# A change to a kernel

A Trainium2 kernel in Tile for eight cores. Each change is traced through the code before it is run; then its result is given, and at the end why.

## The inputs

From the reference program:

~~~python
D_MODEL = 1024
BATCH = 1
SEQ = 512
DEPTH = 1
D_PLE = 256
M_HEADS = 4
M_QK = 128
M_V = 256
M_WIDTH = M_HEADS * M_V
M_CHUNK = 64
CONV_W = 4
A_HEADS = 8
A_DH = 64
A_WIDTH = A_HEADS * A_DH
IDX_HEADS = 8
IDX_DH = 64
TOPK_MAX = 256
Q_BLOCK = 128
REL_BUCKETS = 32
REL_MAX_DIST = 128
D_MIX = M_WIDTH + A_WIDTH
EPS = 1e-6
PROJ_SIZES = [
    M_HEADS * M_QK,
    M_HEADS * M_QK,
    M_WIDTH,
    M_WIDTH,
    M_WIDTH,
    2 * M_HEADS,
    A_WIDTH,
    A_WIDTH,
    A_WIDTH,
    A_WIDTH,
    IDX_HEADS * IDX_DH,
    IDX_DH,
    IDX_HEADS,
]
PROJ_TOTAL = int(sum(PROJ_SIZES))
SPLIT_POINTS = [int(v) for v in np.cumsum(PROJ_SIZES)[:-1]]
kernel_name = "hybrid_mlstm_dsa_parallel_heads"
_drawn_inputs = setup_float32
def setup_float32(seed: int = 0) -> dict:
    key = jax.random.key(0)
    ks = jax.random.split(key, 16)
    f32 = jnp.float32
    x = jax.random.normal(ks[0], (BATCH, SEQ, D_MODEL), f32)
    p = jax.random.normal(ks[1], (DEPTH, BATCH, SEQ, D_PLE), f32)
    w_in = jax.random.normal(ks[2], (DEPTH, D_MODEL, PROJ_TOTAL), f32) * D_MODEL ** -0.5
    i_bias = 0.1 * jax.random.normal(ks[3], (DEPTH, M_HEADS), f32)
    f_bias = jnp.linspace(3.0, 6.0, M_HEADS, dtype=f32)[None] + 0.1 * jax.random.normal(ks[4], (DEPTH, M_HEADS), f32)
    b_gate = jnp.concatenate([i_bias, f_bias], axis=-1)
    conv_w = jax.random.normal(ks[5], (DEPTH, CONV_W, 2 * M_HEADS * M_QK), f32) * CONV_W ** -0.5
    w_out = jax.random.normal(ks[6], (DEPTH, D_MIX, D_MODEL), f32) * D_MIX ** -0.5
    norm_in = 1.0 + 0.1 * jax.random.normal(ks[7], (DEPTH, D_MODEL), f32)
    m_norm = 1.0 + 0.1 * jax.random.normal(ks[8], (DEPTH, M_WIDTH), f32)
    rel_bias = 0.5 * jax.random.normal(ks[9], (REL_BUCKETS, A_HEADS), f32)
    w_ple = jax.random.normal(ks[10], (DEPTH, D_PLE, D_MODEL), f32) * D_PLE ** -0.5
    w_ple_gate = jax.random.normal(ks[11], (DEPTH, D_MODEL, D_MODEL), f32) * D_MODEL ** -0.5
    norm_final = 1.0 + 0.1 * jax.random.normal(ks[12], (D_MODEL,), f32)
    return {"x": x, "p": p, "w_in": w_in, "b_gate": b_gate, "conv_w": conv_w, "w_out": w_out,
            "norm_in": norm_in, "m_norm": m_norm, "rel_bias": rel_bias, "w_ple": w_ple,
            "w_ple_gate": w_ple_gate, "norm_final": norm_final}
def setup_float32(seed=0):
    import zlib
    import numpy as np
    out = dict(_drawn_inputs(seed))
    spreads = {}
    factors = {}
    for name, (base, spread) in spreads.items():
        noise = np.random.default_rng([zlib.crc32(name.encode()), seed]).standard_normal(out[name].shape)
        drawn = base * np.exp(spread * noise) if base else spread * noise
        out[name] = __import__('jax').numpy.asarray(drawn.astype(out[name].dtype))
    for name, factor in factors.items():
        out[name] = (out[name] * factor).astype(out[name].dtype)
    return out
def setup_inputs():
    return {k: jnp.asarray(v).astype(jnp.bfloat16) for k, v in setup_float32(0).items()}
~~~

## The kernel

This version passes the check below. Lines that stand in the diff are not repeated here, as marked.

~~~python
import math
import numpy as np
from concourse import mybir
import concourse.bass as bass
from concourse.libnrt import PhysicalAddress, logical_to_physical_core_id
from concourse.replica_groups import get_cc_xor_peer_info
f32 = mybir.dt.float32
bf = mybir.dt.bfloat16
ALU = mybir.AluOpType
AF = mybir.ActivationFunctionType
AX = mybir.AxisListType
ET = mybir.EngineType
CORES = ("core_a", "core_b", "hbm")
EPS = 1e-6
BIG = 1e30
GRP = [list(range(8))]
def input_shard_spec():
    return {"p": (None, None, CORES, None), "x": (None, CORES, None), "m_norm": (None, CORES)}
def _bf16(a):
    import ml_dtypes
    return np.ascontiguousarray(a.astype(ml_dtypes.bfloat16))
def _constants():
    p = np.arange(128)
    ident = np.eye(128)
    sel = np.zeros((128, 2, 128))
    for j in range(2):
        for m in range(128):
            sel[64 * j + m % 64, j, m] = 1.0
    delta = (p[:, None] % 64 == np.arange(64)[None, :]).astype(np.float64)
    flip = (p[:, None] // 64 == p[None, :] // 64) & (p[:, None] % 64 == 63 - p[None, :] % 64)
    rowsel = np.zeros((128, 8, 128))
    for e in range(8):
        for part in range(3):
            rowsel[part * 8 + e, e, :] = 1.0
    cb = np.concatenate([ident, sel.reshape(128, 256), delta, flip.astype(np.float64)], axis=1)
    tri = (p[:, None] <= p[None, :]).astype(np.float64)
    swap = (p[:, None] == (p[None, :] + 64) % 128).astype(np.float64)
    pair = (p[:, None] % 64 == p[None, :] % 64).astype(np.float64)
    cf = np.concatenate([tri, swap], axis=1).astype(np.float32)
    dist = np.maximum(511 - np.arange(1024), 0)
    lg = np.log(np.maximum(dist, 1).astype(np.float32) / np.float32(16))
    large = 16 + (lg / np.float32(math.log(8.0)) * np.float32(16)).astype(np.int32)
    bucket = np.where(dist < 16, dist, np.minimum(large, 31))
    onehot = (np.arange(32)[:, None] == bucket[None, :]).astype(np.float64)
    half = p // 64
    t = p % 64
    mask = np.zeros((8, 128, 256))
    for c in range(8):
        s = half[:, None] * 256 + np.arange(256)[None, :]
        mask[c] = np.where(s <= (c * 64 + t)[:, None], 0.0, -BIG)
    return _bf16(cb), cf, pair.astype(np.float32), _bf16(onehot), _bf16(mask), _bf16(rowsel[0:24].reshape(24, 1024))
def kernel(tc, ins, outs):
    nc = tc.nc
    V, S, G, T = nc.vector, nc.scalar, nc.gpsimd, nc.tensor
    cb_np, cf_np, pair_np, oh_np, mask_np, rs_np = _constants()
    cb_d = nc.inline_tensor(cb_np, name="k_cb")
    cf_d = nc.inline_tensor(cf_np, name="k_cf")
    pair_d = nc.inline_tensor(pair_np, name="k_pair")
    oh_d = nc.inline_tensor(oh_np, name="k_oh")
    mask_d = nc.inline_tensor(mask_np, name="k_mask")
    rs_d = nc.inline_tensor(rs_np, name="k_rs")
    win = ins["w_in"][0]
    x_d = ins["x"][0]
    with tc.sbuf_pool(name="sb", bufs=1) as sb, \
            tc.sbuf_pool(name="wk", bufs=2) as wk, \
            tc.psum_pool(name="ps", bufs=4) as ps, \
            tc.tile_pool(name="dr", bufs=1, space=bass.MemoryType.DRAM) as drp:
        def mm_tile(shape, dt=f32, name="mm"):
            return ps.tile(shape, dt, name=name, tag="mm", bufs=4)
        def lg_tile(shape, dt=f32, name="lg"):
            return ps.tile(shape, dt, name=name, tag="lg", bufs=4)
        def st(shape, name, dt=bf):
            return sb.tile(shape, dt, name=name)
        def dma(out, in_):
            return nc.sync.dma_start(out=out, in_=in_)
        def wload(tile_ap, off, n):
            return dma(tile_ap, win[:, bass.ds(off, n)].rearrange("(k p) n -> p k n", p=128))
        ikr = st([128, 8, 64], "ikr")
        uT = st([128, 8, 512], "uT")
        uTv = uT[:].rearrange("p k (r t) -> p k r t", r=8)
        qr = st([128, 8, 64], "qr")
        kr = st([128, 9, 512], "kr")
        vr = st([128, 8, 4, 64], "vr")
        azr = st([128, 8, 64], "azr")
        hr = st([128, 8, 2, 64], "hr")
        qkx = st([128, 2, 512], "qkx")
        V.memset(qr[:], 0.0)
        evs = [st([128, 8, 256], "ev%d" % f) for f in range(2)]
        def after(inst, dep):
            tc.add_manual_dep(inst.ins, dep.ins.name, mybir.DependencyInfo(mybir.DependencyClass.Sync, mybir.DependencyReason.DATA), reason="queue order")
        with tc.manual_schedule(engines={ET.PE, ET.Activation, ET.DVE, ET.Pool, ET.SP}), \
# ... lines 92 to 97 stand in the diff
            pair = st([128, 128], "pair", f32)
            dma(pair[:], pair_d[:, :])
            sm8 = st([8, 128], "sm8")
            dma(sm8[:], ins["norm_in"][0].rearrange("(k p) -> k p", p=128))
            cb = st([128, 576], "cb")
            dma(cb[:], cb_d[:, :])
            ident = cb[:, 0:128]
            sel = cb[:, 128:384].rearrange("p (j m) -> p j m", j=2)
            delta = cb[:, 384:448]
            flip = cb[:, 448:576]
            wik = st([128, 8, 72], "wik")
            dma(wik[:], win[:, 6664:6736].rearrange("(k p) n -> p k n", p=128))
            wiq = st([128, 8, 512], "wiq")
            for q in range(2):
                dma(wiq[:, 4 * q:4 * q + 4, :], win[512 * q:512 * q + 512, 6152:6664].rearrange("(k p) n -> p k n", p=128))
            pid = nc.sync.partition_id()
            head = pid // 2
            gpid = nc.gpsimd.partition_id()
            ghead = gpid // 2
            oh = st([32, 576], "oh")
            dma(oh[:], oh_d[:, bass.ds(448 - pid * 64, 576)])
            rb = st([32, 8], "rb")
            dma(rb[:], ins["rel_bias"][:, :])
            maskc = st([128, 256], "maskc")
            dma(maskc[:], mask_d[bass.ds(pid, 1), :, :].rearrange("a p f -> (a p) f"))
# ... lines 123 to 129 stand in the diff
            iqbd = st([128, 4, 2, 64], "iqbd")
            G.memset(iqbd[:], 0.0)
            ones_b = st([128, 128], "ones_b")
            G.memset(ones_b[:], 1.0)
            pad = st([128, 515], "pad")
            G.memset(pad[:, 0:3], 0.0)
            qkscale = st([128, 1], "qkscale", f32)
            G.memset(qkscale[0:64], 0.125)
            G.memset(qkscale[64:128], 1.0)
            c1e18 = st([128, 1], "c1e18", f32)
            G.memset(c1e18[:], 1e-18)
            ones_f = st([128, 128], "ones_f", f32)
            zer = st([128, 512], "zer", f32)
            ssq = st([128, 1], "ssq", f32)
            rstd = st([128, 1], "rstd", f32)
            junk = st([128, 512], "junk")
            S.activation(out=junk[:], in_=x2[:], func=AF.Square, accum_out=ssq[:])
            ssp = mm_tile([128, 1], name="ssp")
            T.matmul(ssp[:], lhsT=pair[:], rhs=ssq[:], start=True, stop=True)
            gp = mm_tile([128, 8], bf, name="gp")
            T.transpose(gp[:], sm8[:, :], cb[0:8, 0:8])
            gcol = st([128, 8], "gcol", f32)
            V.tensor_scalar(out=rstd[:], in0=ssp[:], scalar1=1.0 / 1024, scalar2=EPS, op0=ALU.mult, op1=ALU.add)
            G.tensor_tensor(out=rstd[:], in0=rstd[:], in1=mhalf[:], op=ALU.pow)
            V.tensor_copy(gcol[:], gp[:])
            uo = st([128, 512], "uo")
            V.tensor_scalar(out=uo[:], in0=x2[:], scalar1=rstd[:], scalar2=None, op0=ALU.mult)
            tp = mm_tile([128, 4, 2, 64], bf, name="tp")
            for c in range(4):
                T.transpose(tp[:, c, :, :].rearrange("p a b -> p (a b)"), uo[:, 128 * c:128 * c + 128], ident)
            uTo = st([128, 8, 64], "uTo")
            V.tensor_tensor(out=uTo[:].rearrange("p (d c) t -> p d c t", d=2), in0=tp[:].rearrange("p c d t -> p d c t"),
                            in1=gcol[:].rearrange("p (d c) -> p d c", d=2).unsqueeze(3).broadcast_to([128, 2, 4, 64]), op=ALU.mult)
            ikp = mm_tile([128, 64], name="ikp")
            for k in range(8):
                for d in range(2):
                    T.matmul(ikp[64 * d:64 * d + 64, :], lhsT=wik[:, k, 0:64], rhs=uTo[:, k, :], start=k == 0, stop=k == 7)
            iko = st([128, 64], "iko")
# ... lines 168 to 174 stand in the diff
            for j in range(4):
                for k in range(8):
                    T.matmul(iqp[:, j, :], lhsT=wiq[:, k, 128 * j:128 * j + 128], rhs=uTo[:, k, :], start=k == 0, stop=k == 7)
            iwp = mm_tile([128, 4], name="iwp")
            for k in range(8):
                for d in range(2):
                    T.matmul(iwp[64 * d:64 * d + 64, :], lhsT=uTo[:, k, :], rhs=wik[:, k, 64 + d::2], start=k == 0, stop=k == 7)
            S.activation(out=iqbd[0:64, :, 0, :], in_=iqp[0:64], func=AF.Copy)
            V.tensor_copy(iqbd[64:128, :, 1, :], iqp[64:128])
            iws = st([128, 4], "iws", f32)
            V.tensor_scalar(out=iws[:], in0=iwp[:], scalar1=float(64 ** -0.5 * 8 ** -0.5), scalar2=None, op0=ALU.mult)
            wsel = st([128, 4, 64], "wsel")
            V.tensor_tensor(out=wsel[:], in0=delta.unsqueeze(1).broadcast_to([128, 4, 64]), in1=iws[:].unsqueeze(2).broadcast_to([128, 4, 64]), op=ALU.mult)
            bsb = st([8, 576], "bsb")
            for d in range(2):
# ... lines 190 to 207 stand in the diff
            rsl = st([24, 8, 128], "rsl")
# ... lines 209 to 236 stand in the diff
                T.matmul(qk[:], lhsT=iqbd[:, j, :, :], rhs=ikr[:], start=True, stop=True)
                if j % 2 == 0:
                    S.activation(out=rel[:, j, :], in_=qk[:], func=AF.Relu)
                else:
                    V.tensor_scalar(out=rel[:, j, :], in0=qk[:], scalar1=0.0, scalar2=None, op0=ALU.max)
            scp = mm_tile([128, 256], name="scp")
            for j in range(4):
                for hf in range(2):
                    T.matmul(scp[64 * hf:64 * hf + 64, :], lhsT=wsel[:, j, :], rhs=rel[:, j, 256 * hf:256 * hf + 256], start=j == 0, stop=j == 3)
            sc0 = st([128, 256], "sc0", f32)
            V.tensor_tensor(out=sc0[:], in0=scp[:], in1=maskc[:], op=ALU.add)
            L = st([128, 128], "L", f32)
            scw = st([128, 256], "scw", f32)
            def topk(r0, r1):
                for r in range(r0, r1):
                    src = sc0 if r == 0 else scw
                    V.max(out=L[:, 8 * r:8 * r + 8], in_=src[:])
                    if r < 15:
                        V.match_replace(out=scw[:], in_to_replace=L[:, 8 * r:8 * r + 8], in_values=src[:], imm_value=-3e38)
            def proj(w, name, m=128):
                pt = mm_tile([m, 512], name=name)
                for k in range(8):
                    T.matmul(pt[:], lhsT=w[:, k, :], rhs=uT[:, k, :], start=k == 0, stop=k == 7)
                return pt
            G.memset(ones_f[:], 1.0)
            G.memset(zer[:], 0.0)
            p2 = proj(w2, "p2")
            qkT = st([128, 512], "qkT")
            S.activation(out=qkT[:], in_=p2[:], func=AF.Copy, scale=qkscale[:])
            qs = qkT[0:64, :].rearrange("p (s f) -> p s f", s=8)
            for arm in tc.SwitchCoreId([ET.Pool], n=128):
                par = arm.logical & 1
# ... lines 269 to 329 stand in the diff
            res = st([128, 2, 8], "res", f32)
            G.tensor_copy(parts[:, 0, :], abv)
            G.tensor_tensor(out=res[:, 0, :], in0=abv, in1=parts[:, 0, :], op=ALU.subtract)
# ... lines 333 to 376 stand in the diff
                lg = lg_tile([128, 512], name="lg")
                T.matmul(lg[:], lhsT=qr[:, 2 * j:2 * j + 2, :], rhs=kr[:, 2 * j + 1, :], start=True, stop=False, skip_group_check=True)
                T.matmul(lg[:], lhsT=flip, rhs=bias[:, j, :], start=False, stop=True, skip_group_check=True)
                lgs.append(lg)
            PT = st([128, 4, 512], "PT")
            sts = []
            def stmm(i):
                w = 512 - 128 * i
                stt = mm_tile([128, 512], name="st")
                T.matmul(stt[:, 0:w], lhsT=km[:, 128 * i:128 * i + 128], rhs=qm[:, 128 * i:512], start=True, stop=True)
                sts.append(stt)
# ... lines 388 to 401 stand in the diff
            V.tensor_copy(mrg[:, 128:129], lsw[:, 127:128])
            thr = st([128, 1], "thr", f32)
            V.tensor_reduce(out=thr[:], in_=mrg[:], axis=AX.X, op=ALU.max)
# ... lines 405 to 422 stand in the diff
            feat = st([128, 12, 64], "feat")
            Ps = []
            hold = {}
            def soft(j):
                lgm = wk.tile([128, 512], f32, name="lgm", bufs=3)
                nmx = wk.tile([128, 1], f32, name="nmx", bufs=4)
                V.tensor_tensor_reduce(out=lgm[:], in0=lgs[j][:], in1=mkf[:], scale=-1.0, scalar=3e38, op0=ALU.add, op1=ALU.min, accum_out=nmx[:])
                P = wk.tile([128, 512], bf, name="P", bufs=4)
                sm = wk.tile([128, 1], f32, name="sm", bufs=4)
                S.activation(out=P[:], in_=lgm[:], func=AF.Exp, scale=-1.0, bias=nmx[:], accum_out=sm[:])
                Ps.append((P, sm))
            def scale(j):
                P, sm = Ps[j]
                V.reciprocal(out=sm[:], in_=sm[:])
                V.tensor_scalar(out=P[:], in0=P[:], scalar1=sm[:], scalar2=None, op0=ALU.mult)
            def transp(j):
                P, sm = Ps[j]
                pt_ = mm_tile([128, 4, 128], bf, name="ptp2")
                for c in range(4):
# ... lines 442 to 448 stand in the diff
                    V.tensor_copy(pts[:], hold[j][:])
                hold[j] = pts
            def av(j):
                for d in range(2):
                    h = 2 * j + d
# ... lines 454 to 496 stand in the diff
            evac(3, V)
            av(2)
            pT = st([128, 2, 64], "pT")
            ptp = mm_tile([128, 2, 64], bf, name="ptp")
            for k in range(2):
                T.transpose(ptp[:, k, :], po[:, 128 * k:128 * k + 128], cb[0:64, 0:64])
            S.activation(out=pT[:], in_=ptp[:], func=AF.Copy)
            av(3)
            hN = lg_tile([128, 512], name="hN")
            T.matmul(hN[:], lhsT=ident, rhs=x2[:], start=True, stop=False, skip_group_check=True)
# ... lines 507 to 512 stand in the diff
                    T.matmul(ssm[:, h, :], lhsT=ones_b[:], rhs=hr[:, 2 * h + e, 1, :], start=e == 0, stop=e == 1)
            rsm = st([128, 4, 64], "rsm", f32)
            S.activation(out=rsm[:], in_=ssm[:], func=AF.Ln, scale=1.0 / 256, bias=c1e18[:])
            S.activation(out=rsm[:], in_=rsm[:], func=AF.Exp, scale=-0.5)
            S.preload_act_table_set("exp_and_others")
# ... lines 518 to 534 stand in the diff
            hTp = mm_tile([128, 4, 2, 64], bf, name="hTp")
            hT = st([128, 8, 64], "hT")
            for c in range(4):
                T.transpose(hTp[:, c, :, :].rearrange("p a b -> p (a b)"), hb[:, 128 * c:128 * c + 128], ident)
            for e in range(2):
                o_ = hT[:].rearrange("p (d c) t -> p c d t", d=2)[:, 2 * e:2 * e + 2]
                if e == 0:
                    S.activation(out=o_, in_=hTp[:, 0:2], func=AF.Copy)
                else:
                    V.tensor_copy(o_, hTp[:, 2:4])
            xp = st([128, 512], "xp", f32)
            V.tensor_tensor(out=xp[:], in0=hN[:], in1=pleh[:], op=ALU.add)
            gNs = [mm_tile([128, 256], name="gN") for _ in range(2)]
            for f in range(2):
                for k in (0, 1, 4, 5, 2, 3, 6, 7):
                    for dh in range(2):
                        T.matmul(gNs[f][64 * dh:64 * dh + 64, :], lhsT=hT[:, k, :], rhs=wg[:, k, 512 * dh + 256 * f:512 * dh + 256 * f + 256], start=k == 0, stop=k == 7)
            hp = st([128, 512], "hp", f32)
            th = st([128, 512], "th")
            s2 = st([128, 2], "s2", f32)
            for f in range(2):
                fs = slice(256 * f, 256 * f + 256)
                S.activation(out=th[:, fs], in_=gNs[f][:], func=AF.Tanh, scale=0.5)
                V.tensor_tensor(out=th[:, fs], in0=th[:, fs], in1=pleh[:, fs], op=ALU.mult)
                V.tensor_tensor(out=hp[:, fs], in0=th[:, fs], in1=xp[:, fs], op=ALU.add)
                S.activation(out=junk[:, fs], in_=hp[:, fs], func=AF.Square, accum_out=s2[:, f:f + 1])
            s2p = mm_tile([128, 1], name="s2p")
            for f in range(2):
                T.matmul(s2p[:], lhsT=pair[:], rhs=s2[:, f:f + 1], start=f == 0, stop=f == 1)
            r2 = st([128, 1], "r2", f32)
            V.tensor_scalar(out=r2[:], in0=s2p[:], scalar1=1.0 / 1024, scalar2=EPS, op0=ALU.mult, op1=ALU.add)
            G.tensor_tensor(out=r2[:], in0=r2[:], in1=mhalf[:], op=ALU.pow)
            on = st([128, 512], "on")
            for f in range(2):
                fs = slice(256 * f, 256 * f + 256)
                V.scalar_tensor_tensor(out=on[:, fs], in0=hp[:, fs], scalar=r2[:], in1=gfin[:, fs], op0=ALU.mult, op1=ALU.mult)
                n_o = bc(evs[f][:], on[:, fs], remote_sem=s_os[f], repeat="R p f -> S p R f")
                cc.wait_inc(s_os[f], n_o, acquire=[evs[f][:]])
            for f in range(2):
                for dh in range(2):
                    dma(outs[0][0].rearrange("(r t) d -> t r d", t=64)[:, :, 512 * dh + 256 * f:512 * dh + 256 * f + 256], evs[f][64 * dh:64 * dh + 64])
~~~

## The check

Each version is built for the chip and then run in the instruction-level simulator with its race detector on. The run must end, and the outputs must be finite and agree with the reference within bounds. A version can fail by a data race, a semaphore race, a deadlock, NaN or inf, wrong values, a read of memory that it has not written, or a refusal by the build. The simulator fills memory that was never written with NaN and refuses most reads of bytes that still belong to an earlier tile. Tile gives a tile its slot at its first write; tiles of one tag take their slots in the order in which the code first writes them, while other ready work may be reordered; a deadlock over slots is found when the kernel is built.

## Change 1, to the kernel above

~~~diff
--- before.py
+++ after.py
@@ -92,6 +92,8 @@
                 tc.collective(replica_groups=GRP, shared_outs=[ikr[:], uT[:], qr[:], kr[:], vr[:], azr[:], hr[:], qkx[:]] + [e[:] for e in evs], sems=10) as cc:
             s_ik, s_u, s_q, s_k, s_v, s_z, s_h, s_x, *s_os = cc.sems
             bc = cc.remote_dma_broadcast_einops
+            def token():
+                return G.memset(tokt[:], 0.0)
             x2 = st([128, 512], "x2")
             for dh in range(2):
                 (nc.scalar if dh else nc.sync).dma_start(out=x2[64 * dh:64 * dh + 64, :], in_=x_d[:, 512 * dh:512 * dh + 512])
@@ -123,7 +125,7 @@
             w2 = st([128, 8, 128], "w2")
             wload(w2[:, :, 0:64], pid * 64 + 4104, 64)
             wload(w2[:, :, 64:128], pid * 64 + 4616, 64)
-            S.preload_act_table_set("silu_and_others")
+            S.preload_act_table_set("natural_log_exp_and_others")
             mhalf = st([128, 1], "mhalf", f32)
             G.memset(mhalf[:], -0.5)
             tokt = st([128, 1], "tokt", f32)
@@ -168,7 +170,7 @@
             S.activation(out=iko[:], in_=ikp[:], func=AF.Copy)
             n_ik = bc(ikr[:], iko[:], remote_sem=s_ik, repeat="R p f -> S p R f")
             n_u = bc(uTv, uTo[:], remote_sem=s_u, repeat="R p k f -> S p k R f")
-            tok_u = G.memset(tokt[:], 0.0)
+            tok_u = token()
             cc.wait_inc(s_ik, n_ik, acquire=[ikr[:]])
             cc.wait_inc(s_u, n_u, acquire=[uT[:]])
             iqp = mm_tile([128, 4, 64], name="iqp")
@@ -190,18 +192,20 @@
                 bp = mm_tile([8, 288], name="bp")
                 T.matmul(bp[:], lhsT=rb[:], rhs=oh[:, 288 * d:288 * d + 288], start=True, stop=True)
                 S.activation(out=bsb[:, 288 * d:288 * d + 288], in_=bp[:], func=AF.Copy)
-            wqk = st([128, 8, 128], "wqk")
-            held = wload(wqk[:], head * 128 + (pid % 2) * 512, 128)
+            wv = st([128, 8, 200], "wv")
+            held = wload(wv[:, :, 0:128], pid * 128 + 1024, 128)
             after(held, tok_u)
-            small = st([5, 128], "small")
-            dma(small[0:4, :], ins["conv_w"][0][:, bass.ds(head * 128 + (pid % 2) * 512, 128)])
-            dma(small[4:5, :], ins["m_norm"][:, :])
-            wv = st([128, 8, 200], "wv")
-            wload(wv[:, :, 0:128], pid * 128 + 1024, 128)
             wload(wv[:, :, 128:192], pid * 64 + 5128, 64)
             dma(wv[:, :, 192:200], win[:, 4096:4104].rearrange("(k p) n -> p k n", p=128))
             bg = st([128, 8], "bg")
             dma(bg[:], ins["b_gate"][0:1, :].to_broadcast([128, 8]))
+            w3 = st([128, 8, 64], "w3")
+            wload(w3[:], pid * 64 + 5640, 64)
+            wqk = st([128, 8, 128], "wqk")
+            wload(wqk[:], head * 128 + (pid % 2) * 512, 128)
+            small = st([5, 128], "small")
+            dma(small[0:4, :], ins["conv_w"][0][:, bass.ds(head * 128 + (pid % 2) * 512, 128)])
+            dma(small[4:5, :], ins["m_norm"][:, :])
             cf = st([128, 256], "cf", f32)
             dma(cf[:], cf_d[:, :])
             tri, swap = cf[:, 0:128], cf[:, 128:256]
@@ -209,28 +213,15 @@
             dma(rsl[:].rearrange("p a b -> p (a b)"), rs_d[:, :])
             wz = st([128, 8, 128], "wz")
             wload(wz[:], pid * 128 + 3072, 128)
+            wo_ = st([128, 8, 128], "wo_")
             bdr = drp.tile([8, 576], bf, name="bdr")
-            dma(bdr[:], bsb[:])
             bias = st([128, 4, 512], "bias")
             b0 = bdr[:]
-            for d in range(2):
-                dma(bias[64 * d:64 * d + 64], bass.AP(tensor=b0.tensor, offset=b0.offset + 576 * d, ap=[[1, 64], [1152, 4], [1, 512]]))
-            w3 = st([128, 8, 64], "w3")
-            wload(w3[:], pid * 64 + 5640, 64)
-            wo_ = st([128, 8, 128], "wo_")
-            wload(wo_[:], pid * 128 + 2048, 128)
             po = st([64, 256], "po")
-            dma(po[:], ins["p"][0, 0])
             wple = st([128, 2, 1024], "wple")
-            dma(wple[:], ins["w_ple"][0].rearrange("(k p) n -> p k n", p=128))
             wout = st([128, 12, 1024], "wout")
-            for q in range(3):
-                dma(wout[:, 4 * q:4 * q + 4, :], ins["w_out"][0][512 * q:512 * q + 512, :].rearrange("(k p) n -> p k n", p=128))
+            wg = st([128, 8, 1024], "wg")
             gfin = st([128, 512], "gfin")
-            for dh in range(2):
-                dma(gfin[64 * dh:64 * dh + 64, :], ins["norm_final"][512 * dh:512 * dh + 512].unsqueeze(0).to_broadcast([64, 512]))
-            wg = st([128, 8, 1024], "wg")
-            dma(wg[:, 0:4, :], ins["w_ple_gate"][0][0:512, :].rearrange("(k p) n -> p k n", p=128))
             rel = st([128, 4, 512], "rel")
             for j in range(4):
                 qk = lg_tile([128, 512], name="qk")
@@ -269,61 +260,47 @@
                 hs = slice(64 * par, 64 * par + 64)
                 n_q = bc(qr[hs], qs, remote_sem=s_q, rearrange="R p S f -> S p R f")
                 n_k = bc(kr[hs, 1 - par:9 - par, :], qkT[64:128, :], remote_sem=s_k, repeat="R p f -> S p R f")
+            tok_k = token()
             cc.wait_inc(s_q, n_q, acquire=[qr[:]])
             cc.wait_inc(s_k, n_k, acquire=[kr[:]])
-            topk(0, 12)
-            pq = proj(wqk, "pmq")
-            S.activation(out=pad[:, 3:515], in_=pq[:], func=AF.Copy)
-            colp = mm_tile([128, 16], bf, name="colp")
-            T.transpose(colp[:, 0:5], small[:, :], cb[0:5, 0:5])
-            cols = st([128, 5], "cols", f32)
-            S.activation(out=cols[:], in_=colp[:, 0:5], func=AF.Copy)
-            diag = st([128, 4, 128], "diag")
-            G.tensor_tensor(out=diag[:], in0=ident.unsqueeze(1).broadcast_to([128, 4, 128]),
-                            in1=cols[:, 0:4].unsqueeze(2).broadcast_to([128, 4, 128]), op=ALU.mult)
+            topk(0, 13)
             vm = st([128, 4, 192], "vm")
             gi = st([128, 4, 2], "gi", f32)
             g8 = st([128, 4, 8], "g8", f32)
-            def pvmm(i):
+            for i in range(4):
                 pv = mm_tile([128, 200], name="pv")
                 for k in range(8):
                     T.matmul(pv[:], lhsT=uT[:, k, 128 * i:128 * i + 128], rhs=wv[:, k, :], start=k == 0, stop=k == 7)
                 S.activation(out=g8[:, i, :], in_=pv[:, 192:200], func=AF.Copy)
                 S.activation(out=vm[:, i, :], in_=pv[:, 0:192], func=AF.Copy)
-            pvmm(0)
-            pvmm(1)
-            pc = mm_tile([128, 512], name="pc")
-            for j in range(4):
-                T.matmul(pc[:], lhsT=diag[:, j, :], rhs=pad[:, j:j + 512], start=j == 0, stop=j == 3)
-            qko = st([128, 512], "qko")
-            S.activation(out=qko[:], in_=pc[:], func=AF.Silu)
-            pvmm(2)
-            pvmm(3)
-            S.preload_act_table_set("natural_log_exp_and_others")
-            for arm in tc.SwitchCoreId([ET.Pool], n=128):
-                par = arm.logical & 1
-                peer = get_cc_xor_peer_info(arm.logical, 1, node_id_4=arm.node_id_4)
-                cc.remote_dma(qkx[:, par, :], qko[:], remote_sem=s_x, pid=peer.peer_pid, routing_id=peer.peer_routing_id, dma_engine_mask=peer.peer_dma_mask)
-                G.tensor_copy(qkx[:, par, :], qko[:])
-            cc.wait_inc(s_x, 16, acquire=[qkx[:]])
             G.tensor_tensor(out=gi[:].unsqueeze(3), in0=g8[:].rearrange("p i (a h) -> p i a h", a=2)[:, :, :, bass.ds(ghead, 1)],
                             in1=bg[:].rearrange("p (a h) -> p a h", a=2)[:, :, bass.ds(ghead, 1)].unsqueeze(1).broadcast_to([128, 4, 2, 1]), op=ALU.add)
+            n_v = bc(vr[:], vm[:, :, 128:192], remote_sem=s_v, repeat="R p a f -> S p R a f")
+            tok_v = token()
+            cc.wait_inc(s_v, n_v, acquire=[vr[:]])
             fabs = st([128, 4], "fabs", f32)
             S.activation(out=fabs[:], in_=gi[:, :, 1], func=AF.Abs)
             S.activation(out=fabs[:], in_=fabs[:], func=AF.Exp, scale=-1.0)
             lf = st([128, 4], "lf", f32)
             S.activation(out=lf[:], in_=gi[:, :, 1], func=AF.Relu, scale=-1.0)
             S.activation(out=fabs[:], in_=fabs[:], func=AF.Ln, bias=1.0)
+            S.preload_act_table_set("silu_and_others")
             G.tensor_tensor(out=lf[:], in0=lf[:], in1=fabs[:], op=ALU.add)
-            n_v = bc(vr[:], vm[:, :, 128:192], remote_sem=s_v, repeat="R p a f -> S p R a f")
-            cc.wait_inc(s_v, n_v, acquire=[vr[:]])
-            pz = proj(wz, "pz")
+            p3 = proj(w3, "p3", 64)
+            azT = st([64, 512], "azT")
+            S.activation(out=azT[:], in_=p3[:], func=AF.Silu)
+            azs = azT[:].rearrange("p (s f) -> p s f", s=8)
             bp_ = mm_tile([128, 4], name="bcum")
             T.matmul(bp_[:], lhsT=tri, rhs=lf[:], start=True, stop=False, skip_group_check=True)
             for q in range(3):
                 T.matmul(bp_[:, q + 1:4], lhsT=ones_f[:], rhs=lf[:, 0:3 - q], start=False, stop=q == 2, skip_group_check=True)
             ab = st([128, 2, 4], "ab", f32)
             S.activation(out=ab[:, 1, :], in_=bp_[:], func=AF.Copy, scale=-1.0)
+            for arm in tc.SwitchCoreId([ET.Pool], n=128):
+                par = arm.logical & 1
+                n_z = bc(azr[64 * par:64 * par + 64], azs, remote_sem=s_z, rearrange="R p S f -> S p R f")
+            tok_z = token()
+            cc.wait_inc(s_z, n_z, acquire=[azr[:]])
             G.tensor_tensor(out=ab[:, 0, :], in0=gi[:, :, 0], in1=ab[:, 1, :], op=ALU.subtract)
             abv = ab[:].rearrange("p e i -> p (e i)")
             parts = st([128, 3, 8], "parts")
@@ -333,44 +310,69 @@
             G.tensor_copy(parts[:, 1, :], res[:, 0, :])
             G.tensor_tensor(out=res[:, 1, :], in0=res[:, 0, :], in1=parts[:, 1, :], op=ALU.subtract)
             G.tensor_copy(parts[:, 2, :], res[:, 1, :])
-            p3 = proj(w3, "p3", 64)
+            colp = mm_tile([128, 16], bf, name="colp")
+            T.transpose(colp[:, 0:5], small[:, :], cb[0:5, 0:5])
+            cols = st([128, 5], "cols", f32)
+            S.activation(out=cols[:], in_=colp[:, 0:5], func=AF.Copy)
+            diag = st([128, 4, 128], "diag")
+            G.tensor_tensor(out=diag[:], in0=ident.unsqueeze(1).broadcast_to([128, 4, 128]),
+                            in1=cols[:, 0:4].unsqueeze(2).broadcast_to([128, 4, 128]), op=ALU.mult)
+            pq = proj(wqk, "pmq")
+            S.activation(out=pad[:, 3:515], in_=pq[:], func=AF.Copy)
             trp = mm_tile([24, 128], bf, name="trp")
             T.transpose(trp[:], parts[:].rearrange("p a b -> p (a b)"), ident)
             trs = st([24, 128], "trs")
             S.activation(out=trs[:], in_=trp[:], func=AF.Copy)
+            pz = mm_tile([128, 512], name="pz")
+            for k in range(4):
+                T.matmul(pz[:], lhsT=wz[:, k, :], rhs=uT[:, k, :], start=k == 0, stop=False)
+            pc = mm_tile([128, 512], name="pc")
+            for j in range(4):
+                T.matmul(pc[:], lhsT=diag[:, j, :], rhs=pad[:, j:j + 512], start=j == 0, stop=j == 3)
+            qko = st([128, 512], "qko")
+            S.activation(out=qko[:], in_=pc[:], func=AF.Silu)
             rows = []
             for e in range(2):
                 rw = lg_tile([128, 4, 128], name="rw")
                 for i in range(4):
                     T.matmul(rw[:, i, :], lhsT=rsl[:, 4 * e + i, :], rhs=trs[:], start=True, stop=True)
                 rows.append(rw[:].rearrange("p a b -> p (a b)"))
+            for k in range(4, 8):
+                T.matmul(pz[:], lhsT=wz[:, k, :], rhs=uT[:, k, :], start=False, stop=k == 7)
             lnc = st([128, 4], "lnc", f32)
             G.tensor_scalar(out=lnc[:], in0=ab[:, 0, :], scalar1=float(math.log(128 ** -0.5)), scalar2=None, op0=ALU.add)
+            mn4 = st([128, 1], "mn4", f32)
+            G.tensor_scalar(out=mn4[:], in0=cols[:, 4:5], scalar1=0.5, scalar2=None, op0=ALU.mult)
+            for arm in tc.SwitchCoreId([ET.Pool], n=128):
+                par = arm.logical & 1
+                peer = get_cc_xor_peer_info(arm.logical, 1, node_id_4=arm.node_id_4)
+                cc.remote_dma(qkx[:, par, :], qko[:], remote_sem=s_x, pid=peer.peer_pid, routing_id=peer.peer_routing_id, dma_engine_mask=peer.peer_dma_mask)
+                G.tensor_copy(qkx[:, par, :], qko[:])
+            tok_x = token()
+            cc.wait_inc(s_x, 16, acquire=[qkx[:]])
             M = st([128, 512], "M", f32)
             V.tensor_tensor_scan(out=M[:], data0=rows[0], data1=zer[:], initial=0.0, op0=ALU.max, op1=ALU.max)
-            topk(12, 16)
+            topk(13, 16)
             nm = st([128, 512], "nm", f32)
             S.activation(out=nm[:], in_=rows[1], func=AF.Copy)
             G.tensor_tensor(out=nm[:], in0=nm[:], in1=M[:], op=ALU.add)
+            sz = st([128, 512], "sz")
+            S.activation(out=sz[:], in_=pz[:], func=AF.Silu)
+            S.preload_act_table_set("exp_and_others")
             E = st([128, 4, 512], "E")
-            for i in range(4):
+            def expo(i):
                 S.activation(out=E[:, i, 128 * i:512], in_=M[:, 128 * i:512], func=AF.Exp, scale=-1.0, bias=lnc[:, i:i + 1])
                 dsl = E[:, i, 128 * i:128 * i + 128]
                 G.affine_select(out=dsl, in_=dsl, pattern=[[1, 128]], compare_op=ALU.is_ge, fill=0.0, base=0, channel_multiplier=-1)
+            expo(0)
+            expo(1)
+            poo = proj(wo_, "poo")
+            to = st([128, 512], "to")
+            S.activation(out=to[:], in_=poo[:], func=AF.Tanh, scale=0.5)
+            expo(2)
+            expo(3)
             em = st([128, 512], "em", f32)
             S.activation(out=em[:], in_=nm[:], func=AF.Exp, scale=-1.0)
-            S.preload_act_table_set("silu_and_others")
-            azT = st([64, 512], "azT")
-            S.activation(out=azT[:], in_=p3[:], func=AF.Silu)
-            azs = azT[:].rearrange("p (s f) -> p s f", s=8)
-            for arm in tc.SwitchCoreId([ET.Pool], n=128):
-                par = arm.logical & 1
-                n_z = bc(azr[64 * par:64 * par + 64], azs, remote_sem=s_z, rearrange="R p S f -> S p R f")
-            cc.wait_inc(s_z, n_z, acquire=[azr[:]])
-            sz = st([128, 512], "sz")
-            S.activation(out=sz[:], in_=pz[:], func=AF.Silu)
-            S.preload_act_table_set("exp_and_others")
-            poo = proj(wo_, "poo")
             qm, km = qkx[:, 0, :], qkx[:, 1, :]
             lgs = []
             def lgmm(j):
@@ -388,14 +390,14 @@
             def ptmul(i):
                 w = 512 - 128 * i
                 V.tensor_tensor(out=PT[:, i, 128 * i:512], in0=sts[i][:, 0:w], in1=E[:, i, 128 * i:512], op=ALU.mult)
-            lsw = lg_tile([128, 128], name="lsw")
+            lgmm(0)
+            lsw = mm_tile([128, 128], name="lsw")
+            mkp = mm_tile([128, 512], name="mkp")
             T.matmul(lsw[:], lhsT=swap, rhs=L[:], start=True, stop=True)
             stmm(0)
             stmm(1)
+            lgmm(1)
             stmm(2)
-            stmm(3)
-            for j in range(2):
-                lgmm(j)
             mrg = st([128, 129], "mrg", f32)
             V.tensor_tensor(out=mrg[:, 0:127], in0=lsw[:, 126::-1], in1=L[:, 0:127], op=ALU.min)
             V.tensor_copy(mrg[:, 127:128], L[:, 127:128])
@@ -405,18 +407,15 @@
             V.tensor_scalar(out=thr[:], in0=thr[:], scalar1=-0.1 * BIG, scalar2=None, op0=ALU.max)
             msk = st([128, 256], "msk")
             V.tensor_scalar(out=msk[:], in0=sc0[:], scalar1=thr[:], scalar2=-BIG, op0=ALU.is_lt, op1=ALU.mult)
-            mkp = mm_tile([128, 512], name="mkp")
             for d in range(2):
                 T.matmul(mkp[:, 256 * d:256 * d + 256], lhsT=sel[:, d, :], rhs=msk[:], start=True, stop=True)
             mkf = st([128, 512], "mkf")
             S.activation(out=mkf[:], in_=mkp[:], func=AF.Copy)
-            ptmul(0)
-            ptmul(1)
+            stmm(3)
             lgmm(2)
-            to = st([128, 512], "to")
-            S.activation(out=to[:], in_=poo[:], func=AF.Tanh, scale=0.5)
-            mn4 = st([128, 1], "mn4", f32)
-            G.tensor_scalar(out=mn4[:], in0=cols[:, 4:5], scalar1=0.5, scalar2=None, op0=ALU.mult)
+            lgmm(3)
+            for i in range(4):
+                ptmul(i)
             gt = st([128, 512], "gt")
             G.tensor_scalar(out=gt[:], in0=to[:], scalar1=1.0, scalar2=mn4[:], op0=ALU.add, op1=ALU.mult)
             G.tensor_tensor(out=gt[:], in0=gt[:], in1=sz[:], op=ALU.mult)
@@ -442,7 +441,7 @@
                     T.transpose(pt_[:, c, :], P[:, 128 * c:128 * c + 128], ident)
                 hold[j] = pt_
             def evac(j, eng):
-                pts = wk.tile([128, 4, 128], bf, name="pts")
+                pts = wk.tile([128, 4, 128], bf, name="pts", bufs=4)
                 if eng is S:
                     S.activation(out=pts[:], in_=hold[j][:], func=AF.Copy)
                 else:
@@ -454,43 +453,39 @@
                     for c in range(4):
                         T.matmul(haT[64 * d:64 * d + 64, j, :], lhsT=vr[:, h, c, :], rhs=hold[j][:, c, 64 * d:64 * d + 64], start=c == 0, stop=c == 3)
             soft(0)
-            ptmul(2)
-            ptmul(3)
-            soft(1)
             den = mm_tile([128, 512], name="den")
             for i in range(4):
                 T.matmul(den[:, 128 * i:512], lhsT=ones_b[:], rhs=PT[:, i, 128 * i:512], start=i == 0, stop=i == 3, skip_group_check=True)
+            dn = st([128, 512], "dn", f32)
             num = mm_tile([128, 512], name="num")
             for i in range(4):
                 T.matmul(num[:, 128 * i:512], lhsT=vm[:, i, 0:128], rhs=PT[:, i, 128 * i:512], start=i == 0, stop=i == 3, skip_group_check=True)
-            dn = st([128, 512], "dn", f32)
             S.activation(out=dn[:], in_=den[:], func=AF.Abs)
-            scale(0)
-            transp(0)
+            soft(1)
             hg = st([128, 8, 2, 64], "hg")
             nq = st([128, 512], "nq", f32)
             S.activation(out=nq[:], in_=num[:], func=AF.Square)
             V.scalar_tensor_tensor(out=dn[:], in0=em[:], scalar=float(math.exp(28.0)), in1=dn[:], op0=ALU.min, op1=ALU.max)
             S.activation(out=dn[:], in_=dn[:], func=AF.Square, scale=1e-3)
-            lgmm(3)
+            V.tensor_tensor(out=hg[:, :, 0, :], in0=num[:].rearrange("p (s f) -> p s f", s=8), in1=gt[:].rearrange("p (s f) -> p s f", s=8), op=ALU.mult)
+            scale(0)
+            transp(0)
+            V.tensor_tensor(out=hg[:, :, 1, :], in0=nq[:].rearrange("p (s f) -> p s f", s=8), in1=dn[:].rearrange("p (s f) -> p s f", s=8), op=ALU.add)
+            n_h = bc(hr[:].rearrange("p r a f -> p r (a f)"), hg[:].rearrange("p s a f -> p s (a f)"), remote_sem=s_h, rearrange="R p S f -> S p R f")
+            tok_h = token()
+            cc.wait_inc(s_h, n_h, acquire=[hr[:]])
+            soft(2)
+            evac(0, S)
+            haT = lg_tile([128, 4, 64], name="haT")
             scale(1)
             transp(1)
-            V.tensor_tensor(out=hg[:, :, 0, :], in0=num[:].rearrange("p (s f) -> p s f", s=8), in1=gt[:].rearrange("p (s f) -> p s f", s=8), op=ALU.mult)
-            evac(0, S)
-            V.tensor_tensor(out=hg[:, :, 1, :], in0=nq[:].rearrange("p (s f) -> p s f", s=8), in1=dn[:].rearrange("p (s f) -> p s f", s=8), op=ALU.add)
-            n_h = bc(hr[:].rearrange("p r a f -> p r (a f)"), hg[:].rearrange("p s a f -> p s (a f)"), remote_sem=s_h, rearrange="R p S f -> S p R f")
-            tok_h = G.memset(tokt[:], 0.0)
-            cc.wait_inc(s_h, n_h, acquire=[hr[:]])
-            after(dma(wg[:, 4:8, :], ins["w_ple_gate"][0][512:1024, :].rearrange("(k p) n -> p k n", p=128)), tok_h)
-            soft(2)
+            soft(3)
             S.preload_act_table_set("natural_log_exp_and_others")
-            soft(3)
-            haT = lg_tile([128, 4, 64], name="haT")
             evac(1, V)
+            av(0)
             scale(2)
-            av(0)
+            transp(2)
             av(1)
-            transp(2)
             evac(2, S)
             scale(3)
             transp(3)
@@ -507,6 +502,12 @@
             for d in range(2):
                 sl = slice(64 * d, 64 * d + 64)
                 V.tensor_tensor(out=feat[sl, 8:12, :], in0=haT[sl], in1=azr[sl, d::2, :], op=ALU.mult)
+            plp = mm_tile([128, 512], name="plp")
+            for k in range(2):
+                for dh in range(2):
+                    T.matmul(plp[64 * dh:64 * dh + 64, :], lhsT=pT[:, k, :], rhs=wple[:, k, 512 * dh:512 * dh + 512], start=k == 0, stop=k == 1)
+            pleh = st([128, 512], "pleh")
+            S.activation(out=pleh[:], in_=plp[:], func=AF.Copy, scale=0.5)
             ssm = mm_tile([128, 4, 64], name="ssm")
             for h in range(4):
                 for e in range(2):
@@ -518,17 +519,28 @@
             for k in range(8, 12):
                 for dh in range(2):
                     T.matmul(hN[64 * dh:64 * dh + 64, :], lhsT=feat[:, k, :], rhs=wout[:, k, 512 * dh:512 * dh + 512], start=False, stop=False, skip_group_check=True)
-            plp = mm_tile([128, 512], name="plp")
-            for k in range(2):
-                for dh in range(2):
-                    T.matmul(plp[64 * dh:64 * dh + 64, :], lhsT=pT[:, k, :], rhs=wple[:, k, 512 * dh:512 * dh + 512], start=k == 0, stop=k == 1)
-            pleh = st([128, 512], "pleh")
-            S.activation(out=pleh[:], in_=plp[:], func=AF.Copy, scale=0.5)
             for e in range(2):
                 V.tensor_tensor(out=feat[:, e:8:2, :], in0=hr[:, e::2, 0, :], in1=rsm[:], op=ALU.mult)
             for n_, k in enumerate((0, 2, 4, 6, 1, 3, 5, 7)):
                 for dh in range(2):
                     T.matmul(hN[64 * dh:64 * dh + 64, :], lhsT=feat[:, k, :], rhs=wout[:, k, 512 * dh:512 * dh + 512], start=False, stop=n_ == 7, skip_group_check=True)
+            def wpart(t, name, a, b):
+                return dma(t[:, a:b, :], ins[name][0][128 * a:128 * b, :].rearrange("(k p) n -> p k n", p=128))
+            wload(wo_[:], pid * 128 + 2048, 128)
+            after(dma(bdr[:], bsb[:]), tok_v)
+            for d in range(2):
+                dma(bias[64 * d:64 * d + 64], bass.AP(tensor=b0.tensor, offset=b0.offset + 576 * d, ap=[[1, 64], [1152, 4], [1, 512]]))
+            after(dma(po[:], ins["p"][0, 0]), tok_z)
+            wpart(wple, "w_ple", 0, 2)
+            after(wpart(wout, "w_out", 8, 10), tok_x)
+            for a in (10, 0, 2, 4, 6):
+                wpart(wout, "w_out", a, a + 2)
+            for dh in range(2):
+                dma(gfin[64 * dh:64 * dh + 64, :], ins["norm_final"][512 * dh:512 * dh + 512].unsqueeze(0).to_broadcast([64, 512]))
+            wpart(wg, "w_ple_gate", 0, 2)
+            after(wpart(wg, "w_ple_gate", 2, 4), tok_h)
+            wpart(wg, "w_ple_gate", 4, 6)
+            wpart(wg, "w_ple_gate", 6, 8)
             hb = st([128, 512], "hb")
             S.activation(out=hb[:, 0:256], in_=hN[:, 0:256], func=AF.Copy)
             V.tensor_copy(hb[:, 256:512], hN[:, 256:512])
~~~

### Trace

1. The hunks in order.
- `token()` replaces the direct `tokt` memset.
- The first table preload changes to the ln/exp set.
- `wv` and `w3` load earlier; `wqk` and `small` load after them.
- The loads of `wo_`, `bdr`, `bias`, `po`, `wple`, `wout`, `gfin` and `wg` leave the early section; only their `st`/`drp.tile` calls stay.
- `topk` splits at 13. The `pv` work, the `vr` broadcast and the `azr` broadcast move up. The conv path and the `qkx` exchange move down.
- `pz` is split into k 0-3 and 4-7. `poo` moves between `expo(1)` and `expo(2)`.
- `lsw` moves from tag lg to tag mm; the `stmm`/`lgmm`/`ptmul` order changes.
- `pts` gets `bufs=4`; the soft/scale/transp order changes; `plp` moves up.
- The removed loads reappear after the last `hN` matmul, some with `after(..., tok_*)`.

2. Tokens. Is `tokt` allocated before use? `tokt = st([128, 1], "tokt", f32)` precedes the first `token()` call, and nothing printed reads its contents; each call is a Pool memset of one fp32 column. `after(held, tok_u)` now guards the `wv` load instead of `wqk`. Both names exist at that line.

3. Moved early weights. `wv` is written in three column ranges, 0:128, 128:192 and 192:200, before the `pv` loop reads `wv[:, k, :]`. `w3` is loaded before `proj(w3, "p3", 64)`. `wqk` and `small` are loaded before `proj(wqk, "pmq")` and the `small` transpose. Each write stands ahead of its first read in the code, so each read has a recorded producer.

4. PSUM tag mm around the split `pz`. First writes run colp, pmq, trp, pz, pc, then poo. While pz is open, pc takes another slot, and the ones from colp, pmq and trp are freed by ScalarE copies. Two slots share no bank, so pc's start flag cannot clear pz's bits: the Trainium skill's page on PSUM makes the zero region the output's own bank. `k == 0` starts pz and `k == 7` stops it, with no second start. The split keeps the sum.

5. Tag mm at `lsw`, `mkp`, `st`. First-write order is lsw, st0, st1, st2, mkp, st3. With four slots, mkp follows lsw, whose readers build `mrg`, ahead of `thr` and `msk`. For st3, either mkp (read by `mkf`, written before `stmm(3)`) or st0 must be released. `ptmul(0)` on VectorE needs st0 and `E` only, and neither needs st3. No cycle forms.

6. Tag lg. The order is qk0 to qk3, rw0, rw1, lg0, lg1, lg2, lg3, haT, hN. lg2 and lg3 need the rw slots, read by `M` and `nm`; haT needs lg0, freed by `soft(0)`; hN needs lg1, freed by `soft(1)`. Each release precedes its need in the code and does not depend on the waiting write.

7. `lgm` has `bufs=3`: `soft(3)` needs the slot of `soft(0)`, freed by its Exp. `pts` with 4 slots holds four evacuated transposes at once. `plp` reads `pT`, written by the `ptp` copy before it. Nothing closes badly in this group as far as slots go; the contents of `wple` are a separate question, taken next.

8. Does `wo_` have data when `poo = proj(wo_, "poo")` runs? The lines touching it are, in order: `wo_ = st([128, 8, 128], "wo_")`; then `T.matmul(pt[:], lhsT=w[:, k, :], ...)` for k = 0 to 7 with w = `wo_`; then, after all `hN` matmuls, `wload(wo_[:], pid * 128 + 2048, 128)`. The old `wload` just after the `st` call is deleted and no other line printed writes the tile. Dependencies come from the access history as instructions are traced. At the k = 0 matmul that history holds no write, so no wait on a DMA can be generated. The later DMA then counts as a write after a read: it must wait for those eight matmuls. The order is therefore not a mere chance of timing; it is fixed the wrong way round.

9. Could the SP queue being its own stream save it? The DMA stands on SP behind earlier loads and could physically issue early, but the recorded edge runs from the matmul to the DMA. `after(...)` adds edges only onto the DMAs from tokens; none makes a matmul wait for a load. Also, the tile takes its slot at its first write, and the first access here is a read.

10. The same test for the siblings.
- `bias`: `lgmm(j)` reads `bias[:, j, :]` with j = 0, 1, 2, 3, all before `dma(bias[64 * d:64 * d + 64], ...)`.
- `po`: `T.transpose(ptp[:, k, :], po[:, 128 * k:128 * k + 128], ...)` runs for k = 0, 1 before `dma(po[:], ...)`.
- `wple`: the `plp` matmuls precede `wpart(wple, "w_ple", 0, 2)`.
- `wout`: chunks 8 to 11 and then 0 to 7 are read by the `hN` matmuls directly above the block; all six two-chunk loads follow.
- `bdr` is written and then read inside the moved block, in the right order.
- `gfin` and `wg` are read only after the block (the `gNs` matmuls and `on`), so these two are sound: loads 0:2, 2:4, 4:6 and 6:8 cover all eight chunks of `wg`.

11. Does a token create a further cycle? `tok_h` comes from Pool after `n_h`, which needs `hg`, hence `PT` and `gt`. `gt` needs `to`, which needs `poo`, which waits on no load. So the wrongly ordered reads do not block anything by those edges; they go ahead with unwritten bytes. A deadlock would need `poo` to wait for the `wo_` load, and the access history gives no such wait.

12. Remaining places. `mn4` is computed from `cols` after the `cols` copy. `sz` and `to` are written before `gt`. `azs` exists before the `azr` broadcast. `vm` is written before its broadcast. The semaphores `s_q` to `s_x` each keep one sender step and one `wait_inc`. The new preloads put Silu, then exp, around their users; where a set differs it is a matter of table loads, and lines hidden here do not bear on it.

13. Weighing. The order and slot changes close. The moved load block leaves five tiles (`wo_`, `bias`, `po`, `wple`, `wout`) read before any write is traced, on every schedule. The first met is `wo_` in `poo`: its bytes were never written at that moment, and a memory read check or the slot rule should stop it there. NaN from filled memory spreading through `to` would be the later form of the same fault, and a refusal by the builder is another possible label. The forecast is a read of unwritten memory.

Verdict before the run: it reads memory that it has not written, or goes out of bounds (chance of passing: 4 in 100).

### Result

The version read memory that it had not written, or went out of bounds.

~~~text
concourse.bass_interp.WorkerFailure: Worker process crashed during simulation: 1 (exit code 1), 2 (exit code 1), 3 (exit code 1), 4 (exit code 1), 5 (exit code 1), 6 (exit code 1), 7 (exit code 1), 8 (exit code 1)
Worker 1 raised RuntimeError: Attempt to read data for sbuf tensor wo__292 (id: 53) accessed memory that's uninitialized
(The other workers' errors are in this exception's `raised`, and on stderr.)
~~~

## Trying a fix

Steps 8 and 10 found this fault. Worker 1's `wo__292` is the tile `wo_`, which `poo` reads before its moved `wload`; id 53 names the same tile. The traces of `bias`, `po`, `wple` and `wout` have the same slip and are mended too.

~~~diff
--- before.py
+++ after.py
@@ -302,4 +302,12 @@
             tok_z = token()
             cc.wait_inc(s_z, n_z, acquire=[azr[:]])
+            def wpart(t, name, a, b):
+                return dma(t[:, a:b, :], ins[name][0][128 * a:128 * b, :].rearrange("(k p) n -> p k n", p=128))
+            wload(wo_[:], pid * 128 + 2048, 128)
+            after(dma(bdr[:], bsb[:]), tok_v)
+            for d in range(2):
+                dma(bias[64 * d:64 * d + 64], bass.AP(tensor=b0.tensor, offset=b0.offset + 576 * d, ap=[[1, 64], [1152, 4], [1, 512]]))
+            after(dma(po[:], ins["p"][0, 0]), tok_z)
+            wpart(wple, "w_ple", 0, 2)
             G.tensor_tensor(out=ab[:, 0, :], in0=gi[:, :, 0], in1=ab[:, 1, :], op=ALU.subtract)
             abv = ab[:].rearrange("p e i -> p (e i)")
@@ -351,4 +359,7 @@
             tok_x = token()
             cc.wait_inc(s_x, 16, acquire=[qkx[:]])
+            after(wpart(wout, "w_out", 8, 10), tok_x)
+            for a in (10, 0, 2, 4, 6):
+                wpart(wout, "w_out", a, a + 2)
             M = st([128, 512], "M", f32)
             V.tensor_tensor_scan(out=M[:], data0=rows[0], data1=zer[:], initial=0.0, op0=ALU.max, op1=ALU.max)
@@ -525,15 +536,4 @@
                 for dh in range(2):
                     T.matmul(hN[64 * dh:64 * dh + 64, :], lhsT=feat[:, k, :], rhs=wout[:, k, 512 * dh:512 * dh + 512], start=False, stop=n_ == 7, skip_group_check=True)
-            def wpart(t, name, a, b):
-                return dma(t[:, a:b, :], ins[name][0][128 * a:128 * b, :].rearrange("(k p) n -> p k n", p=128))
-            wload(wo_[:], pid * 128 + 2048, 128)
-            after(dma(bdr[:], bsb[:]), tok_v)
-            for d in range(2):
-                dma(bias[64 * d:64 * d + 64], bass.AP(tensor=b0.tensor, offset=b0.offset + 576 * d, ap=[[1, 64], [1152, 4], [1, 512]]))
-            after(dma(po[:], ins["p"][0, 0]), tok_z)
-            wpart(wple, "w_ple", 0, 2)
-            after(wpart(wout, "w_out", 8, 10), tok_x)
-            for a in (10, 0, 2, 4, 6):
-                wpart(wout, "w_out", a, a + 2)
             for dh in range(2):
                 dma(gfin[64 * dh:64 * dh + 64, :], ins["norm_final"][512 * dh:512 * dh + 512].unsqueeze(0).to_broadcast([64, 512]))
~~~

Each of the five tiles is now written in the code before its first read, and the loads keep their order on SP and their token edges. `tok_v`, `tok_z` and `tok_x` depend on none of the tiles loaded behind them, so no cycle appears. Tile sizes stay the same. The risk left is a second fault in the reordered PSUM slots or sends, which the first error may have hidden. Chance of passing: 84 in 100.

The patched version passed the check.

The run confirms that writing the five tiles' loads ahead of their first readers clears the check, and shows no second fault; the patched version was not run on a chip. This cures the fault: the readers now have producers to wait for. The token edges, the order of the loads on SP and the late `wg` loads stay. What the patch takes back is the place in the code, below their readers, of the loads of the five tiles; the write of `bdr` moves up with them. The `wo_` load could also stand earlier, since it has no token. No run tested each move alone.

## Why change 1 failed

The deciding rule is that Tile records dependencies from the access history in code order: a read gets a wait on a load only if that load is written above it. The rule comes from the language's dependency tracking. Before the change, the early loads protected these reads.

A chip would be harmed too: the matmuls would take whatever SBUF held, and `to` and the output would be wrong (not run).

The trace in hindsight. The deciding steps that hold are 8 and 10; the patched version loads all five tiles before their readers. The result settles step 13's doubt over the label: the memory check stopped at `wo_`, before any NaN and without a refusal by the builder. The slot orders of steps 4 to 7 and the orders named in steps 2, 3 and 12 are consistent with the patched version's passing run, which tested none of them alone.

To carry over. When a change moves loads of tiles to a later place in Tile code, find the first reader of every moved tile and check that its load is still written above that reader.
